# A change to a kernel

A Trainium2 kernel in raw Bass. Each change is traced through the code before it is run; then its result is given, and at the end why.

## The inputs

From the reference program:

~~~python
D_MODEL = 1024
BATCH = 1
SEQ = 512
DEPTH = 2
DEC_BATCH = 1
DEC_SEQ = 512
PAST_LEN = 128
N_MEM = 256
MEM_HEADS = 4
MEM_HEAD_DIM = 128
MEM_WIDTH = MEM_HEADS * MEM_HEAD_DIM
MLA_HEADS = 8
MLA_Q_RANK = 384
MLA_KV_RANK = 256
MLA_NOPE = 128
MLA_ROPE = 64
MLA_V = 128
MLA_QK = MLA_NOPE + MLA_ROPE
ROPE_THETA = 10000.0
SWA_HEADS = 16
SWA_KV_HEADS = 2
SWA_HEAD_DIM = 64
SWA_GROUP = SWA_HEADS // SWA_KV_HEADS
WINDOW = 128
BLOCK = 128
MIX_WIDTH = 1024
BRANCH_WIDTH = MIX_WIDTH + MEM_WIDTH
EPS = 1e-6
NEG = -1e30
N_A = (DEPTH + 1) // 2
N_B = DEPTH // 2
IN_A = MLA_Q_RANK + MLA_KV_RANK + MLA_ROPE + MEM_WIDTH + BRANCH_WIDTH
SPLIT_A = (MLA_Q_RANK, MLA_Q_RANK + MLA_KV_RANK, MLA_Q_RANK + MLA_KV_RANK + MLA_ROPE,
           MLA_Q_RANK + MLA_KV_RANK + MLA_ROPE + MEM_WIDTH)
SWA_Q_W = SWA_HEADS * SWA_HEAD_DIM
SWA_KV_W = SWA_KV_HEADS * SWA_HEAD_DIM
IN_B = SWA_Q_W + 2 * SWA_KV_W + MEM_WIDTH + BRANCH_WIDTH
kernel_name = 'hybrid_mla_swa_memory_encoder'
def setup_inputs(seed: int = 0) -> dict:
    key = jax.random.key(seed)
    ks = jax.random.split(key, 24)
    f32 = jnp.float32
    def nrm(k, shape, scale):
        return jax.random.normal(k, shape, f32) * scale
    def gain(k, shape):
        return 1.0 + 0.02 * jax.random.normal(k, shape, f32)
    return {
        'x_prompt': nrm(ks[0], (BATCH, SEQ, D_MODEL), 1.0),
        'x_sample': nrm(ks[1], (DEC_BATCH, DEC_SEQ, D_MODEL), 1.0),
        'mem_prompt': nrm(ks[2], (BATCH, N_MEM, D_MODEL), 1.0),
        'mem_sample': nrm(ks[3], (DEC_BATCH, N_MEM, D_MODEL), 1.0),
        'norm_in': gain(ks[4], (DEPTH, D_MODEL)),
        'w_out': nrm(ks[5], (DEPTH, BRANCH_WIDTH, D_MODEL), BRANCH_WIDTH ** -0.5),
        'mem_norm': gain(ks[6], (DEPTH, D_MODEL)),
        'w_mem_kv': nrm(ks[7], (DEPTH, D_MODEL, 2 * MEM_WIDTH), D_MODEL ** -0.5),
        'mem_q_norm': gain(ks[8], (DEPTH, MEM_HEAD_DIM)),
        'mem_k_norm': gain(ks[9], (DEPTH, MEM_HEAD_DIM)),
        'a_w_in': nrm(ks[10], (N_A, D_MODEL, IN_A), D_MODEL ** -0.5),
        'a_q_a_norm': gain(ks[11], (N_A, MLA_Q_RANK)),
        'a_w_q_b': nrm(ks[12], (N_A, MLA_Q_RANK, MLA_HEADS * MLA_QK), MLA_Q_RANK ** -0.5),
        'a_kv_a_norm': gain(ks[13], (N_A, MLA_KV_RANK)),
        'a_w_kv_b': nrm(ks[14], (N_A, MLA_KV_RANK, MLA_HEADS * (MLA_NOPE + MLA_V)), MLA_KV_RANK ** -0.5),
        'a_q_norm': gain(ks[15], (N_A, MLA_QK)),
        'a_k_norm': gain(ks[16], (N_A, MLA_QK)),
        'b_w_in': nrm(ks[17], (N_B, D_MODEL, IN_B), D_MODEL ** -0.5),
        'b_q_norm': gain(ks[18], (N_B, SWA_HEAD_DIM)),
        'b_k_norm': gain(ks[19], (N_B, SWA_HEAD_DIM)),
        'b_sink': nrm(ks[20], (N_B, SWA_HEADS), 0.5),
    }
def setup_inputs(seed=0):
    import zlib
    import numpy as np
    out = dict(_drawn_inputs(seed))
    spreads = {}
    factors = {'norm_in': 8.0,
     'mem_norm': 8.0,
     'mem_q_norm': 8.0,
     'mem_k_norm': 8.0,
     'a_q_a_norm': 8.0,
     'a_kv_a_norm': 8.0,
     'a_q_norm': 8.0,
     'a_k_norm': 8.0,
     'b_q_norm': 8.0,
     'b_k_norm': 8.0,
     'b_sink': 8.0}
    for name, (base, spread) in spreads.items():
        noise = np.random.default_rng([zlib.crc32(name.encode()), seed]).standard_normal(out[name].shape)
        drawn = base * np.exp(spread * noise) if base else spread * noise
        out[name] = __import__('jax').numpy.asarray(drawn.astype(out[name].dtype))
    for name, factor in factors.items():
        out[name] = (out[name] * factor).astype(out[name].dtype)
    return out
~~~

## The kernel

This version passes the check below. Parts that the changes do not touch are left out, as marked.

~~~python
import numpy as np
import concourse.bass as bass
from concourse import mybir
from concourse.alu_op_type import AluOpType as ALU
from contextlib import ExitStack
fp32 = mybir.dt.float32
fp32r = mybir.dt.float32r
ACT = mybir.ActivationFunctionType
AX = mybir.AxisListType.X
P = 128
GROUPS = 2
LAYERS = 2 * GROUPS
# ... lines 13 to 20 left out
QR, KVR, RO = 384, 256, 64
HA, NOPE, VD = 8, 128, 128
QK = NOPE + RO
# ... lines 24 to 27 left out
CH = 512
EPS = 1e-6
PAIRS = HA // 2
GAINS = ["in0", "in1", "mem0", "mem1", "mq0", "mq1", "mk0", "mk1", "qa", "kva", "qn", "kn", "bq", "bk"]
GAIN_W = [KD, KD, KD, KD, 1, 1, 1, 1, QR // P, KVR // P, 1, 1, 1, 1]
GAIN_AT = {n: sum(GAIN_W[:i]) for i, n in enumerate(GAINS)}
NGAIN = sum(GAIN_W)
# ... lines 35 to 50 left out
def plan():
# ... lines 52 to 62 left out
    def tile(tensor, idx, k, c0, width, lo, last, is_last):
        chunks.setdefault(last, []).append(len(tiles))
        tiles.append((tensor, idx, k, c0, width, lo, last if is_last else None))
    def chunk(names, tensor, idx, ks, c0, width, lo="dve"):
        take(names)
        for k in ks:
            tile(tensor, idx, k, c0, width, lo if isinstance(lo, str) else lo[k], names[-1], k == ks[-1])
# ... lines 70 to 95 left out
    for L in range(LAYERS):
# ... lines 97 to 121 left out
        if l == 0:
# ... lines 123 to 128 left out
            def a_proj(p, what):
                tensor, rows, width = ("qb", QR // P, 2 * QK) if what == "aQ" else ("kvb", KVR // P, CH)
                chunk(tokens(what, L, p), tensor, 0, range(rows), p * width, width)
# ... lines 132 to 135 left out
            take([("aT", L, 0, j) for j in range(6)])
# ... lines 137 to 139 left out
            for p in range(PAIRS):
# ... lines 141 to 156 left out
                if p + 1 < PAIRS:
                    take([("aT", L, p + 1, j) for j in range(6)])
# ... lines 159 to 161 left out
        else:
# ... lines 163 to 166 left out
            take([("bqT", L, 0), ("bkT", L, 0)])
            fill(stream, FILL["b_t"])
            take([("bS", L, 0, s) for s in range(len(SHARED))] + [("bqT", L, 1)])
# ... lines 170 to 173 left out
            for h in range(HB):
# ... lines 175 to 178 left out
                if h % 2 == 0 and h + 4 < HB:
                    take([("bqT", L, h // 2 + 2)])
                if h + 3 == HB // 2:
                    take([("bkT", L, 1)])
# ... lines 183 to 208 left out
def window(i):
    return max(0, i - 1), min(NT - 1, i + 1)
def span(i):
    return (window(i)[1] - window(i)[0] + 1) * P
PB = [[1280 * a + sum((window(j)[1] - window(j)[0] + 1) * P for j in range(i)) for i in range(NT)] for a in range(2)]
def trunk_kernel(nc, x, mem, w_a, w_b, w_out, w_mem, w_qb, w_kvb, gains, rope_gq, rope_gk, sink, cos, sin,
# ... lines 215 to 217 left out
    with ctx:
# ... lines 219 to 238 left out
        krT, _ = place("krT", [P, 2, 2, CH], fp32r)
        qT, o_qT = place("qT", [P, 3, 2, CH], fp32r)
# ... lines 241 to 258 left out
        gcol, _ = place("gcol", [P, NGAIN], fp32)
# ... lines 260 to 284 left out
        with ExitStack() as turn, ExitStack() as block_end:
# ... lines 286 to 303 left out
            hi_done = sem("hi_done")
# ... lines 305 to 327 left out
            def bank(use):
                return psum[USES[use][0]]
# ... lines 330 to 334 left out
                    return self.n[what]
            def full(use):
                return bank_full[USES[use][0]], USES[use][1]
            def read(use):
                return bank_read[USES[use][0]], USES[use][1]
            def store_y(eng, L):
                G = L // 2
                for c in range(2):
                    for i in range(NT):
                        eng.wait_ge(*read(("out", L, c, i)))
                        eng.dma_start(y[G, i * P:(i + 1) * P, c * CH:(c + 1) * CH],
                                      xs_of[:, G, i, c * CH:(c + 1) * CH]).then_inc(out_done, 16)
            def vacant(use):
                return bank_read[USES[use][0]], USES[use][1] - 1
            def tile_free(n):
                return full(TILES[n][6]) if TILES[n][6] is not None else (w_used, sum(t[6] is None for t in TILES[:n + 1]))
# ... lines 351 to 356 stand in the diff
            @block.sync
            def _(sp):
                count = Counts()
                def load_mem(L):
                    if L % 2 == 1:
                        sp.wait_ge(*full(("aS", L - 1, HA - 1, NT - 1)))
                        for h in range(2):
                            sp.dma_start(bias[:, h, :], alibi[h]).then_inc(bias_in[h], 16)
                    elif L > 0:
                        sp.wait_ge(*full(("bS", L - 1, HB - 1, len(SHARED) - 1)))
                    for j in range(NM):
                        sp.dma_start(mem_in[:, j, :], mem[L // 2, j * P:(j + 1) * P, :]).then_inc(mem_loaded[j], 16)
                def load_x(G):
                    for i in range(NT):
                        sp.dma_start(xs_of[:, G, i, :], x[G, i * P:(i + 1) * P, :]).then_inc(x_in[i], 16)
                def load_weights(lo, hi):
                    for n in range(lo, hi):
# ... lines 374 to 399 left out
            def _(act):
# ... lines 401 to 409 left out
                def hi(use, out, in_, gain=None, first=True):
                    if first:
                        act.wait_ge(*full(use))
                    act.activation(out, in_, ACT.Copy, scale=1.0 if gain is None else gain).then_inc(hi_done, 1)
                def square(use, in_, n):
                    act.wait_ge(*full(use))
# ... lines 416 to 421 left out
                def row_squares(rows, i):
                    if count("ssx") > 1:
                        act.wait_ge(ssx_ready, count.n["ssx"] - 1)
                    act.activation(sq_rows, rows[:, i, :], ACT.Square, accum_out=ss_x[:, i:i + 1]).then_inc(ssx_ready, 1)
                def exp_tile(use, in_, out, par, c, last=True):
                    ins = act.activation(out, in_, ACT.Exp, bias=nmax[:, par, c:c + 1], accum_out=psumx[:, par, c:c + 1])
                    if last:
                        ins.then_inc(read(use)[0], 1)
                def tanh(L, j):
                    act.wait_ge(*full(("gate", L, j)))
# ... lines 432 to 452 left out
                def memory_rows(L):
# ... lines 454 to 461 left out
                    for j in range(KD // 2):
                        use = ("memT", L, j)
                        for s in range(2):
                            k = 2 * j + s
                            hi(use, memT[:, 0, k, :], bank(use)[:, s * NMEM:(s + 1) * NMEM],
                               gcol[:, GAIN_AT[f"mem{L % 2}"] + k:GAIN_AT[f"mem{L % 2}"] + k + 1], first=s == 0)
                for dst, src in ((ident[:], ident_in), (gcol[:], gains)):
                    act.dma_start(dst, src).then_inc(first_in, 16)
                for L in range(LAYERS):
# ... lines 471 to 480 left out
                    for j in range(NM):
                        use = ("memV", L, j)
                        hi(use, v0[:, 0, 2 * j:2 * j + 2, :], bank(use)[:].rearrange("p (a b) -> p a b", a=2))
                    for k in range(KD):
                        use = ("xT", L, k)
                        hi(use, actT[:, k, :], bank(use)[:], gcol[:, GAIN_AT[f"in{l}"] + k:GAIN_AT[f"in{l}"] + k + 1])
# ... lines 487 to 497 left out
                    for j in range(MH // 2):
                        use = ("memKT", L, j)
                        hi(use, kT[:, 0, j, :], bank(use)[:], gcol[:, GAIN_AT[f"mk{l}"]:GAIN_AT[f"mk{l}"] + 1])
                    act.wait_ge(gains_ready, 3)
                    gm = gcol[:, GAIN_AT[f"mq{l}"]:GAIN_AT[f"mq{l}"] + 1]
                    def mem_q(m):
                        hi(("mqT", L, m), qT[:, m % 2, 0, :], bank(("mqT", L, m))[:], gm)
                    def mem_exp(m):
                        for j in range(2):
                            use = ("mS", L, m, j)
                            act.wait_ge(max_ready, max_count(L, 2 * m + j + 1))
                            for s in range(2):
                                c = 2 * j + s
                                exp_tile(use, bank(use)[:, s * NMEM:(s + 1) * NMEM],
                                         prob[:, (4 * (m % 2) + c) * NMEM:(4 * (m % 2) + c + 1) * NMEM], m % 2, c, last=s == 1)
# ... lines 513 to 517 left out
                    for m in range(MH):
# ... lines 519 to 521 left out
                        for kt in range(NM):
                            hi(("mPT", L, m, kt), probT[:, 0, 2 * (m % 2) + kt, :], bank(("mPT", L, m, kt))[:])
# ... lines 524 to 528 left out
                    if l == 0:
# ... lines 530 to 536 left out
                        for j in range(5):
                            a = GAIN_AT["qa"] + j
                            hi(("cT", L, j), cT[:, j, 0, :], bank(("cT", L, j))[:], gcol[:, a:a + 1])
                        fill(FILL["a_first_q"])
                        def a_q(p):
                            w_hi_to(CHUNKS["aQ", L, p, NT - 1][-1] + SPLIT)
                            for i in range(NT):
                                square(("aQ", L, p, i), bank(("aQ", L, p, i))[:, 0:2 * QK], 2 * QK)
                            w_hi_to(CHUNKS["aQ", L, p, NT - 1][-1] + SPLIT + 1)
                        def a_kv(p):
                            w_hi_to(CHUNKS["aKV", L, p, NT - 1][-1] + SPLIT)
                            for i in range(NT):
                                use = ("aKV", L, p, i)
                                kv = bank(use)[:].rearrange("p (h c) -> p h c", h=2)
                                square(use, kv[:, :, 0:NOPE], 2 * NOPE)
                                hi(use, vbuf[p % 2][:, 0, i, :].rearrange("p (h c) -> p h c", h=2), kv[:, :, NOPE:], first=False)
                            w_hi_to(CHUNKS["aKV", L, p, NT - 1][-1] + SPLIT + 1)
                        def a_t(p):
                            gq, gk = (gcol[:, GAIN_AT[n]:GAIN_AT[n] + 1] for n in ("qn", "kn"))
                            for j in range(2):
# ... lines 557 to 566 stand in the diff
                                act.wait_ge(max_ready, max_count(L, 2 * MH + NT * h + i + 1))
                                exp_tile(use, bank(use)[:], probS[:, i, :], h % 2, i)
                        def a_pt(h):
                            for k in range(NT):
                                hi(("aPT", L, h, k), probT[:, 0, k, :], bank(("aPT", L, h, k))[:])
                        a_q(0)
                        fill(FILL["a_first_kv"])
                        a_kv(0)
                        fill(FILL["a_first_t"])
                        a_t(0)
                        fill(FILL["a_gates"])
                        chunk_end()
                        for m in range(MH):
                            branch_hi(8 + m, ("mO", L, m))
                        for p in range(PAIRS):
                            if p > 0:
# ... lines 583 to 599 left out
                            fill(FILL["a_pt1"])
                            if p + 1 < PAIRS:
                                a_t(p + 1)
                            branch_hi(2 * p + 1, ("aO", L, 2 * p + 1))
                        fill(FILL["a_last"])
                        w_hi_to(FIRST["out", L, 0, NT - 1] + SPLIT)
                    else:
                        w_hi_to(FIRST["bQ", L, NT - 1] + SPLIT)
                        for i in range(NT):
                            use = ("bKV", L, i)
                            square(use, bank(use)[:, 0:KVB * HD], KVB * HD)
                            hi(use, v0[:, 0, i, :].rearrange("p (c a d) -> p c a d", c=KVB, a=2),
                               bank(use)[:, KVB * HD:2 * KVB * HD].rearrange("p (c d) -> p c d", c=KVB).unsqueeze(2)
                               .to_broadcast([P, KVB, 2, HD]), first=False)
                        w_hi_to(FIRST["bQ2", L, 0, 1] + SPLIT)
# ... lines 615 to 626 stand in the diff
                                hi(("bPT", L, h, s), windowT[h % 2][:, 0, part], bank(("bPT", L, h, s))[:, 0:part.stop - part.start])
                        def b_exp(h):
                            act.wait_ge(max_ready, max_count(L, 2 * MH + h + 1))
                            if h + 2 < HB:
                                act.dma_start(bias[:, h % 2, :], alibi[h + 2]).then_inc(bias_in[h % 2], 16)
                            act.activation(esink[:, h % 2, :], nmax[:, h % 2, :], ACT.Exp, bias=sinks[:, h:h + 1]).then_inc(esink_ready, 1)
                            for s, blocks in enumerate(SHARED):
                                for i in blocks:
                                    n, c = span(i), SHARED_AT[i][1]
                                    exp_tile(("bS", L, h, s), bank(("bS", L, h, s))[:, c:c + n],
                                             prob[:, PB[h % 2][i]:PB[h % 2][i] + n], h % 2, i, last=i == blocks[-1])
                        fill(FILL["b_q"])
                        b_q(0)
                        b_k(0)
                        fill(FILL["b_t"])
# ... lines 642 to 674 left out
            def _(dve):
# ... lines 676 to 687 left out
                def lo(use, out, in_, hi_part, gain=None, last=True, ahead=0):
                    dve.wait_ge(hi_done, count("hi") + ahead)
                    hi_part = hi_part.bitcast(fp32)
                    if gain is None:
                        ins = dve.tensor_tensor(out, in_, hi_part, ALU.subtract)
                    else:
                        ins = dve.scalar_tensor_tensor(out=out, in0=in_, scalar=gain, in1=hi_part, op0=ALU.mult, op1=ALU.subtract)
                    if last:
                        ins.then_inc(read(use)[0], 1)
# ... lines 697 to 705 left out
                def scale_heads(use, out, in_, r, last=True):
                    ins = dve.tensor_tensor(out, in_, r.unsqueeze(2).to_broadcast(list(in_.shape)), ALU.mult)
                    if last:
# ... lines 709 to 718 left out
                def row_norm(rows, i):
                    dve.wait_ge(rrx_ready, count("rrx"))
                    dve.tensor_scalar(xn[i], rows[:, i, :], rr_x[:, i:i + 1], None, ALU.mult).then_inc(xn_ready, 1)
# ... lines 722 to 726 left out
                def gated(use, j, rows=slice(0, P)):
                    dve.wait_ge(*full(use))
                    dve.scalar_tensor_tensor(out=gate[rows, j, :], in0=bank(use)[rows, :], scalar=0.5,
                                                          in1=gate[rows, j, :], op0=ALU.mult, op1=ALU.mult).then_inc(read(use)[0], 1)
# ... lines 731 to 744 left out
                def residual(L, q, b):
                    c, xs = PARTS[L % 2][q][0], xs_of[:, L // 2]
                    use = ("part", L, q, b)
                    dve.wait_ge(*full(use))
# ... lines 749 to 765 left out
                    return dve.reciprocal(rinv[:, par, :], total)
                def normalise(uses, par, tiles):
                    link(over_sum(uses, par))
                    for i, t in enumerate(tiles):
                        dve.tensor_scalar(t, t, rinv[:, par, i:i + 1], None, ALU.mult).then_inc(p_ready, 1)
                def memory_rows(L):
                    if L == 0:
                        for i in range(NM):
                            row_norm(mem_in, i)
                        w_lo_to(FIRST["memV", 0, NM - 1] + SPLIT)
                    else:
                        w_lo_to(FIRST["out", L - 1, 1, NT - 1] + SPLIT)
                    for j in range(KD // 2):
                        use = ("memT", L, j)
                        for s in range(2):
                            k = 2 * j + s
# ... lines 782 to 788 stand in the diff
                    dve.tensor_scalar(a, a, float(width) ** -0.5, None, ALU.mult).then_inc(gains_ready, 1)
                dve.wait_ge(gains_ready, 3)
                for L in range(LAYERS):
                    l, G = L % 2, L // 2
                    xs = xs_of[:, G]
                    if L == 0:
                        memory_rows(0)
                    w_lo_to(FIRST["memV", L, NM - 1] + SPLIT + 2)
                    dve.wait_ge(xn_ready, count.n["rrx"])
                    for i in range(NT):
                        row_norm(xs, i)
                        w_lo_to(FIRST["memV", L, NM - 1] + SPLIT + 3 + i)
                    w_lo_to(FIRST["memK", L, NM - 1] + SPLIT)
                    for j in range(NM):
                        use = ("memV", L, j)
                        lo(use, v0[:, 1, 2 * j:2 * j + 2, :], bank(use)[:].rearrange("p (a b) -> p a b", a=2),
                           v0[:, 0, 2 * j:2 * j + 2, :])
                    for k in range(KD):
                        use = ("xT", L, k)
                        lo(use, actT[:, KD + k, :], bank(use)[:], actT[:, k, :],
                           gcol[:, GAIN_AT[f"in{l}"] + k:GAIN_AT[f"in{l}"] + k + 1])
# ... lines 810 to 822 left out
                    for j in range(MH // 2):
                        use = ("memKT", L, j)
                        lo(use, kT[:, 1, j, :], bank(use)[:], kT[:, 0, j, :], gcol[:, GAIN_AT[f"mk{l}"]:GAIN_AT[f"mk{l}"] + 1])
                    gm = gcol[:, GAIN_AT[f"mq{l}"]:GAIN_AT[f"mq{l}"] + 1]
                    def mem_q(m):
                        lo(("mqT", L, m), qT[:, m % 2, 1, :], bank(("mqT", L, m))[:], qT[:, m % 2, 0, :], gm)
                    def mem_max(m):
                        for j in range(2):
                            use = ("mS", L, m, j)
                            dve.wait_ge(*full(use))
# ... lines 833 to 842 left out
                    for m in range(MH):
# ... lines 844 to 847 left out
                        for kt in range(NM):
                            lo(("mPT", L, m, kt), probT[:, 1, 2 * (m % 2) + kt, :], bank(("mPT", L, m, kt))[:],
# ... lines 850 to 856 left out
                    if l == 0:
# ... lines 858 to 874 left out
                        for j in range(5):
                            a = GAIN_AT["qa"] + j
                            lo(("cT", L, j), cT[:, j, 1, :], bank(("cT", L, j))[:], cT[:, j, 0, :], gcol[:, a:a + 1])
                        fill(FILL["a_first_q"])
                        def a_q(p):
# ... lines 880 to 885 left out
                            for i in range(NT):
                                use = ("aQ", L, p, i)
                                q = bank(use)[:, 0:2 * QK].rearrange("p (h d) -> p h d", h=2)
                                scale_heads(use, rope_in[:, i, :, :], q[:, :, NOPE:], rr[:, 2 * i:2 * i + 2], last=False)
                                scale_heads(use, q_st[:, i, 0:2 * NOPE].rearrange("p (h d) -> p h d", h=2), q[:, :, 0:NOPE],
                                            rr[:, 2 * i:2 * i + 2])
                        def a_kv(p):
                            w_lo_to(CHUNKS["aKV", L, p, NT - 1][-1] + SPLIT)
                            for i in range(NT):
# ... lines 895 to 898 left out
                                lo(use, v[:, 1, i, :].rearrange("p (h c) -> p h c", h=2), kv[:, :, NOPE:],
                                   v[:, 0, i, :].rearrange("p (h c) -> p h c", h=2), last=False)
                            dve.wait_ge(sq_read, count.n["sq"])
                            sv = ss[:, 0:2 * NT].rearrange("p (t h) -> p t h", h=2)
                            dve.tensor_tensor(sv, sv, ss_kr[:].unsqueeze(2).to_broadcast([P, NT, 2]), ALU.add).then_inc(ss_ready, 1)
                            w_lo_to(CHUNKS["aKV", L, p, NT - 1][-1] + SPLIT + 1)
                            wait_rr()
                            for i in range(NT):
                                use = ("aKV", L, p, i)
                                kv = bank(use)[:].rearrange("p (h c) -> p h c", h=2)
                                scale_heads(use, k_st[:, i, 0:2 * NOPE].rearrange("p (h d) -> p h d", h=2), kv[:, :, 0:NOPE],
                                            rr[:, 2 * i:2 * i + 2])
                        def a_t(p):
                            gq, gk = (gcol[:, GAIN_AT[n]:GAIN_AT[n] + 1] for n in ("qn", "kn"))
                            for j in range(2):
# ... lines 914 to 923 stand in the diff
                                dve.wait_ge(*full(use))
                                dve.tensor_reduce(nmax[:, h % 2, i:i + 1], bank(use)[:], AX, ALU.max, negate=True).then_inc(max_ready, 1)
                        def a_p(h):
                            normalise([("aS", L, h, i) for i in range(NT)], h % 2, [probS[:, i, :] for i in range(NT)])
                        def a_pt(h):
                            for k in range(NT):
                                lo(("aPT", L, h, k), probT[:, 1, k, :], bank(("aPT", L, h, k))[:], probT[:, 0, k, :])
                        a_q(0)
                        fill(FILL["a_first_kv"])
                        a_kv(0)
                        fill(FILL["a_first_t"])
                        a_t(0)
                        fill(FILL["a_gates"])
                        chunk_end()
                        for p in range(PAIRS):
# ... lines 939 to 965 left out
                    else:
                        w_lo_to(FIRST["bQ", L, NT - 1] + SPLIT)
                        for i in range(NT):
                            sums(KVB * HD, KVB, ss[:, i * KVB:(i + 1) * KVB])
                            use = ("bKV", L, i)
                            lo(use, v0[:, 1, i, :].rearrange("p (c a d) -> p c a d", c=KVB, a=2),
                               bank(use)[:, KVB * HD:2 * KVB * HD].rearrange("p (c d) -> p c d", c=KVB).unsqueeze(2)
                               .to_broadcast([P, KVB, 2, HD]),
                               v0[:, 0, i, :].rearrange("p (c a d) -> p c a d", c=KVB, a=2), last=False)
                        w_lo_to(FIRST["bQ", L, NT - 1] + SPLIT + 1)
                        wait_rr()
                        for i in range(NT):
                            for a in range(2):
                                scale_heads(("bKV", L, i), ks_b[:, i, :, a, :],
                                            bank(("bKV", L, i))[:, 0:KVB * HD].rearrange("p (c d) -> p c d", c=KVB),
                                            rr[:, i * KVB:(i + 1) * KVB], last=a == 1)
                        after = FIRST["bQ2", L, 0, 1] + SPLIT
                        w_lo_to(after)
                        norm([("bQ", L, i) for i in range(NT)], CH, CH // HD,
# ... lines 985 to 997 stand in the diff
                                part = slice(SHARED_FROM[s], SHARED_FROM[s + 1])
                                lo(("bPT", L, h, s), windowT[h % 2][:, 1, part], bank(("bPT", L, h, s))[:, 0:part.stop - part.start],
                                   windowT[h % 2][:, 0, part])
                        def b_max(h):
                            dve.wait_ge(bias_in[h % 2], 16 * (HB // 2 * G + h // 2 + 1))
                            for s, blocks in enumerate(SHARED):
                                dve.wait_ge(*full(("bS", L, h, s)))
                                for i in blocks:
                                    scores = bank(("bS", L, h, s))[:, SHARED_AT[i][1]:SHARED_AT[i][1] + span(i)]
                                    c0 = (window(i)[0] - i + 1) * P
                                    ins = dve.tensor_tensor_reduce(out=scores, in0=scores, in1=bias[:, h % 2, c0:c0 + span(i)],
                                                                   scale=1.0, scalar=-3.0e38, op0=ALU.add, op1=ALU.max,
                                                                   accum_out=mx[:, h % 2, i:i + 1])
                            link(ins)
                            dve.tensor_scalar(nmax[:, h % 2, :], mx[:, h % 2, :], sinks[:, h:h + 1], -1.0, ALU.max, ALU.mult).then_inc(max_ready, 1)
# ... lines 1013 to 1026 left out
                        for h in range(HB):
# ... lines 1028 to 1036 left out
                            gated(("bO", L, h), h // 2, slice(64 * (h % 2), 64 * (h % 2) + 64))
# ... lines 1038 to 1048 left out
                    for c in range(2):
# ... lines 1050 to 1053 left out
                        for i in range(NT):
                            use = ("out", L, c, i)
                            dve.wait_ge(*full(use))
# ... lines 1057 to 1061 left out
            def _(pool):
# ... lines 1063 to 1079 left out
                def rows(tiles):
# ... lines 1081 to 1091 left out
                def rotate(out, src, a, shape):
                    H = RO // 2
# ... lines 1094 to 1097 left out
                    first = (slice(None),) * (len(shape) - 1) + (slice(0, H),)
                    second = (slice(None),) * (len(shape) - 1) + (slice(H, RO),)
                    nc.gpsimd.tensor_tensor(out, src, cosT, ALU.mult)
                    nc.gpsimd.tensor_tensor(tmp[first], src[second], sinT[first], ALU.mult)
                    ins = nc.gpsimd.tensor_tensor(tmp[second], src[first], sinT[second], ALU.mult)
# ... lines 1103 to 1108 left out
                for L in range(LAYERS):
                    l, G = L % 2, L // 2
                    rows(range(NM))
                    w_lo(FIRST["memV", L, NM - 1] + 3)
                    for i in range(NT):
                        rows([i])
# ... lines 1115 to 1118 left out
                    if L == 0:
                        H = RO // 2
# ... lines 1121 to 1169 left out
                    else:
                        def b_p(h):
                            tiles = []
                            for i in range(NT):
                                n = (window(i)[1] - window(i)[0] + 1) * P
# ... lines 1175 to 1190 left out
                        for h in range(HB):
                            for j in SPLIT_MEM_AT.get(h, ()):
                                branch_lo(j)
                            if h + 2 < HB:
                                b_p(h + 2)
                            if h in LATE_Q:
                                late_scale(*LATE_Q[h])
                            for j in SPLIT_AT.get(h, ()):
                                branch_lo(j)
                        for j in SPLIT_AT[HB]:
                            branch_lo(j)
            @block.tensor
            def _(pe):
                count = Counts()
                def mm3(out, lhs, rhs, start, stop, skip=False):
# ... lines 1206 to 1211 stand in the diff
                        width = TILES[n][4]
                        pe.wait_ge(*tile_split(n))
                        w = (w_hi[:, n % SPLIT, 0:width], w_lo_t[:, n % SPLIT, 0:width])
                        for j, use in enumerate(uses):
                            if k == 0:
                                pe.wait_ge(*vacant(use))
                            lhs, rhs = operands(k, j, w)
                            ins = mm3(outs(use), lhs, rhs, k == 0, k == rows - 1)
                            if k == rows - 1:
                                ins.then_inc(full(use)[0], 1)
                        if k < rows - 1:
                            ins.then_inc(w_used, 1)
                def cols(w, j):
                    return tuple(x[:, j * P:(j + 1) * P] for x in w)
                def hT(k, i=None):
                    s = slice(0, T) if i is None else slice(i * P, (i + 1) * P)
# ... lines 1228 to 1233 left out
                def transposes(use, blocks, last=True, n=P):
                    for c, src in enumerate(blocks):
                        ins = nc.tensor.transpose(bank(use)[:, c * P:(c + 1) * P], src, ident[:])
                    if last:
                        ins.then_inc(full(use)[0], 1)
                def fill(n):
                    for _ in range(n):
# ... lines 1241 to 1245 left out
                        for b, use in enumerate(names):
                            if is_first:
                                pe.wait_ge(*vacant(use))
                            if names[0][0] == "gate":
                                ins = mm3(bank(use)[:], cols(w, b), hT(k), is_first, is_last)
                            elif names[0][0] == "bQ2":
                                for s in range(2):
                                    ins = mm3(bank(use)[:, s * NARROW:(s + 1) * NARROW], hT(k, 2 * b + s),
                                              w, is_first and s == 0, is_last and s == 1, skip=True)
                            else:
                                for s in range(2):
                                    rows = slice((2 * b + s) * P, (2 * b + s + 1) * P)
                                    ins = mm3(bank(use)[:, s * NARROW:(s + 1) * NARROW], (actT[:, k, rows], brlo[:, k, rows]),
                                              w, is_first and s == 0, is_last and s == 1, skip=True)
                            if is_last:
                                ins.then_inc(full(use)[0], 1)
                        if not is_last:
                            ins.then_inc(w_used, 1)
                def memory_rows(L):
                    for j in range(KD // 2):
                        pe.wait_ge(*vacant(("memT", L, j)))
                    for i in range(NM):
                        pe.wait_ge(xn_ready, count("xn"))
                        for k in range(KD):
# ... lines 1270 to 1272 left out
                            if i == NM - 1 and k % 2 == 1:
                                ins.then_inc(full(use)[0], 1)
                pe.wait_ge(first_in, 32)
                for L in range(LAYERS):
# ... lines 1277 to 1285 left out
                    for features in (range(KD - NM), range(KD - NM, KD)):
                        for i in range(NT):
                            if features[0] == 0:
                                pe.wait_ge(xn_ready, count("xn"))
                            for k in features:
# ... lines 1291 to 1294 left out
                                if i == NT - 1:
                                    ins.then_inc(full(use)[0], 1)
# ... lines 1297 to 1312 left out
                    def mem_s(m):
                        pe.wait_ge(*read(("mqT", L, m)))
                        pe.wait_ge(*read(("memKT", L, m // 2)))
                        for j in range(2):
                            use = ("mS", L, m, j)
                            pe.wait_ge(*vacant(use))
                            for s in range(2):
                                i = 2 * j + s
                                ins = mm3(bank(use)[:, s * NMEM:(s + 1) * NMEM],
                                          tuple(qT[:, m % 2, a, i * P:(i + 1) * P] for a in range(2)),
                                          tuple(kT[:, a, m // 2, (m % 2) * NMEM:(m % 2 + 1) * NMEM] for a in range(2)), True, True)
                            ins.then_inc(full(use)[0], 1)
                    def mem_pv(m):
# ... lines 1326 to 1338 left out
                        for kt in range(NM):
                            pe.wait_ge(*read(("mPT", L, m, kt)))
                            ins = mm3(bank(use)[:],
                                      tuple(v0[:, a, 2 * kt + m // 2, (m % 2) * MD:(m % 2 + 1) * MD] for a in range(2)),
                                      tuple(probT[:, a, 2 * (m % 2) + kt, :] for a in range(2)), kt == 0, kt == NM - 1)
                        ins.then_inc(full(use)[0], 1)
# ... lines 1345 to 1354 left out
                    if l == 0:
# ... lines 1356 to 1365 left out
                        def a_proj(p, what):
                            j0, rows, width = (0, QR // P, 2 * QK) if what == "aQ" else (QR // P, KVR // P, CH)
                            for j in range(rows):
                                pe.wait_ge(*read(("cT", L, j0 + j)))
                            project([(what, L, p, i) for i in range(NT)], rows,
                                    lambda k, i, w: (tuple(cT[:, j0 + k, a, i * P:(i + 1) * P] for a in range(2)), w),
                                    lambda use: bank(use)[:, 0:width])
                        def a_t(p):
                            for i in range(NT):
                                pe.wait_ge(*read(("aQ", L, p, i)))
                                pe.wait_ge(*read(("aKV", L, p, i)))
                            pe.wait_ge(q_rope, PAIRS * G + p + 1)
                            pe.wait_ge(k_rope, PAIRS * G + p + 1)
                            for j, (st, c) in enumerate(((q_st, 0), (q_st, 1), (k_st, 0), (k_st, 1), (q_st, 2), (k_st, 2))):
                                pe.wait_ge(*vacant(("aT", L, p, j)))
                                transposes(("aT", L, p, j), [st[:, i, c * P:(c + 1) * P] for i in range(NT)])
                        def a_s(h):
                            p, s = h // 2, h % 2
                            for j in (s, 2 + s, 4, 5):
                                pe.wait_ge(*read(("aT", L, p, j)))
                            for i in range(NT):
                                use = ("aS", L, h, i)
# ... lines 1388 to 1395 stand in the diff
                                use = ("aPT", L, h, k)
                                pe.wait_ge(*vacant(use))
                                transposes(use, [probS[:, i, k * P:(k + 1) * P] for i in range(NT)])
                        def a_o(h):
                            use = ("aO", L, h)
                            pe.wait_ge(*vacant(use))
                            v = vbuf[(h // 2) % 2]
                            for k in range(NT):
                                pe.wait_ge(*read(("aPT", L, h, k)))
                                ins = mm3(bank(use)[:], tuple(v[:, a, k, (h % 2) * VD:(h % 2 + 1) * VD] for a in range(2)),
                                          tuple(probT[:, a, k, :] for a in range(2)), k == 0, k == NT - 1)
                            ins.then_inc(full(use)[0], 1)
                        a_proj(0, "aQ")
                        fill(FILL["a_first_kv"])
                        a_proj(0, "aKV")
# ... lines 1411 to 1436 left out
                    else:
                        tok_chunk([("bKV", L, i) for i in range(NT)], 2 * KVB * HD)
                        tok_chunk([("bQ", L, i) for i in range(NT)], CH)
                        def b_q(j):
                            if j < 4:
                                for i in range(NT):
                                    pe.wait_ge(*read(("bQ", L, i)))
                            else:
                                pe.wait_ge(late_q, 8 * G + (4 if j < 6 else 8))
                            pe.wait_ge(*vacant(("bqT", L, j)))
                            transposes(("bqT", L, j), [qs_b[:, i, j * P:(j + 1) * P] for i in range(NT)])
                        def b_k(c):
                            for i in range(NT):
                                pe.wait_ge(*read(("bKV", L, i)))
                            pe.wait_ge(*vacant(("bkT", L, c)))
                            transposes(("bkT", L, c), [ks_b[:, i, c, :, :].rearrange("p a d -> p (a d)") for i in range(NT)])
                        def b_s(h):
                            pe.wait_ge(*read(("bqT", L, h // 2)))
                            pe.wait_ge(*read(("bkT", L, h // (HB // KVB))))
                            for s, blocks in enumerate(SHARED):
                                use = ("bS", L, h, s)
# ... lines 1458 to 1467 stand in the diff
                                use = ("bPT", L, h, s)
                                pe.wait_ge(*vacant(use))
                                parts = []
                                for k in blocks:
                                    for i in range(window(k)[0], window(k)[1] + 1):
                                        a = PB[h % 2][i] + (k - window(i)[0]) * P
                                        parts.append(prob[:, a:a + P])
                                pe.wait_ge(p_pool, pool_count(L, NT * (MH + h) + i + 1))
                                transposes(use, parts)
                        def b_o(h):
                            use = ("bO", L, h)
                            pe.wait_ge(*vacant(use))
                            c = h // (HB // KVB)
                            order = [k for blocks in SHARED for k in blocks]
                            for k in order:
                                lo_q, hi_q = window(k)
                                s, col = SHARED_AT[k]
                                pe.wait_ge(*read(("bPT", L, h, s)))
                                ins = mm3(bank(use)[:, lo_q * P:(hi_q + 1) * P],
                                          tuple(v0[:, a, k, c * P:(c + 1) * P] for a in range(2)),
                                          tuple(windowT[h % 2][:, a, SHARED_FROM[s] + col:SHARED_FROM[s] + col + span(k)]
                                                for a in range(2)), k == order[0], k == order[-1], skip=True)
                            ins.then_inc(full(use)[0], 1)
# ... lines 1491 to 1558 left out
~~~

## The check

Each version is built for the chip and then run in the instruction-level simulator with its race detector on. The run must end, and the outputs must be finite and agree with the reference within bounds. A version can fail by a data race, a semaphore race, a deadlock, NaN or inf, wrong values, a read of memory that it has not written, or a refusal by the build. The simulator fills memory that was never written with NaN and refuses most reads of bytes that still belong to an earlier tile.

## Change 1, to the kernel above

~~~diff
--- before.py
+++ after.py
@@ -351,6 +351,8 @@
             def tile_split(n):
                 eng = TILES[n][5]
                 return w_lo_dve if eng == "dve" else w_lo_pool, sum(t[5] == eng for t in TILES[:n + 1])
+            def half(a):
+                return slice(64 * a, 64 * a + 64)
             def late_heads(c, b):
                 return qs_b[:, 2 * b:2 * b + 2, CH + c * NARROW:CH + (c + 1) * NARROW]
             block = block_end.enter_context(nc.Block())
@@ -557,10 +559,12 @@
                                 hi(("aT", L, p, j), qT[:, j, 0, :], bank(("aT", L, p, j))[:], gq)
                             for j in range(2):
                                 hi(("aT", L, p, 2 + j), kT[:, 0, j, :], bank(("aT", L, p, 2 + j))[:], gk)
-                            hi(("aT", L, p, 4), qT[:, 2, 0, :], bank(("aT", L, p, 4))[:])
                             for j in range(2):
-                                hi(("aT", L, p, 5), krT[64 * j:64 * j + 64, 0, j, :],
-                                   bank(("aT", L, p, 5))[64 * j:64 * j + 64, :], first=j == 0)
+                                hi(("aT", L, p, 4), qT[half(j), 2, j, :], bank(("aT", L, p, 4))[half(j), :], first=j == 0)
+                            for to in (0, 1):
+                                for j in range(2):
+                                    hi(("aT", L, p, 5), krT[half(j ^ to), 0, j, :], bank(("aT", L, p, 5))[half(j), :],
+                                       first=to == 0 and j == 0)
                         def a_exp(h):
                             for i in range(NT):
                                 use = ("aS", L, h, i)
@@ -615,12 +619,11 @@
                         for i in range(NT):
                             square(("bQ", L, i), bank(("bQ", L, i))[:], CH)
                         def b_q(j):
-                            hi(("bqT", L, j), qT[:, j % 3, 0, :], bank(("bqT", L, j))[:], gcol[:, GAIN_AT["bq"]:GAIN_AT["bq"] + 1])
+                            for a in range(2):
+                                hi(("bqT", L, j), qT[half(a), j % 3, a, :], bank(("bqT", L, j))[half(a), :],
+                                   gcol[half(a), GAIN_AT["bq"]:GAIN_AT["bq"] + 1], first=a == 0)
                         def b_k(c):
-                            for a in range(2):
-                                rows = slice(64 * a, 64 * a + 64)
-                                hi(("bkT", L, c), krT[rows, 0, a, :], bank(("bkT", L, c))[rows, :],
-                                   gcol[rows, GAIN_AT["bk"]:GAIN_AT["bk"] + 1], first=a == 0)
+                            hi(("bkT", L, c), krT[:, 0, 0, :], bank(("bkT", L, c))[:], gcol[:, GAIN_AT["bk"]:GAIN_AT["bk"] + 1])
                         def b_pt(h):
                             for s in range(len(SHARED)):
                                 part = slice(SHARED_FROM[s], SHARED_FROM[s + 1])
@@ -782,7 +785,8 @@
                             lo(use, memT[:, 1, k, :], bank(use)[:, s * NMEM:(s + 1) * NMEM], memT[:, 0, k, :],
                                gcol[:, GAIN_AT[f"mem{L % 2}"] + k:GAIN_AT[f"mem{L % 2}"] + k + 1], last=s == 1, ahead=1 - s)
                 dve.memset(mhalf[:], -0.5).then_inc(mhalf_set, 1)
-                dve.memset(krT[:].bitcast(fp32), 0.0)
+                for s in range(2):
+                    dve.memset(krT[half(1 - s), 1, s, :].bitcast(fp32), 0.0)
                 dve.wait_ge(first_in, 32)
                 for n, columns, width in (("mq0", 2, MD), ("qn", 1, QK), ("bq", 1, HD)):
                     a = gcol[:, GAIN_AT[n]:GAIN_AT[n] + columns]
@@ -914,10 +918,13 @@
                                 lo(("aT", L, p, j), qT[:, j, 1, :], bank(("aT", L, p, j))[:], qT[:, j, 0, :], gq)
                             for j in range(2):
                                 lo(("aT", L, p, 2 + j), kT[:, 1, j, :], bank(("aT", L, p, 2 + j))[:], kT[:, 0, j, :], gk)
-                            lo(("aT", L, p, 4), qT[:, 2, 1, :], bank(("aT", L, p, 4))[:], qT[:, 2, 0, :])
                             for j in range(2):
-                                rows = slice(64 * j, 64 * j + 64)
-                                lo(("aT", L, p, 5), krT[rows, 1, j, :], bank(("aT", L, p, 5))[rows, :], krT[rows, 0, j, :], last=j == 1)
+                                lo(("aT", L, p, 4), qT[half(1 - j), 2, j, :], bank(("aT", L, p, 4))[half(j), :],
+                                   qT[half(j), 2, j, :], last=j == 1)
+                            for j in range(2):
+                                lo(("aT", L, p, 5), krT[half(j), 1, j, :], bank(("aT", L, p, 5))[half(j), :],
+                                   krT[half(j), 0, j, :], last=j == 1, ahead=2 * j)
+                            count("hi", 2)
                         def a_max(h):
                             for i in range(NT):
                                 use = ("aS", L, h, i)
@@ -985,13 +992,12 @@
                              lambda use: bank(use)[:].rearrange("p (h d) -> p h d", d=HD),
                              lambda i: qs_b[:, i, 0:CH].rearrange("p (h d) -> p h d", d=HD), after)
                         def b_q(j):
-                            lo(("bqT", L, j), qT[:, j % 3, 1, :], bank(("bqT", L, j))[:], qT[:, j % 3, 0, :],
-                               gcol[:, GAIN_AT["bq"]:GAIN_AT["bq"] + 1])
+                            for a in range(2):
+                                lo(("bqT", L, j), qT[half(1 - a), j % 3, a, :], bank(("bqT", L, j))[half(a), :],
+                                   qT[half(a), j % 3, a, :], gcol[half(a), GAIN_AT["bq"]:GAIN_AT["bq"] + 1], last=a == 1)
                         def b_k(c):
-                            for a in range(2):
-                                rows = slice(64 * a, 64 * a + 64)
-                                lo(("bkT", L, c), krT[rows, 1, a, :], bank(("bkT", L, c))[rows, :], krT[rows, 0, a, :],
-                                   gcol[rows, GAIN_AT["bk"]:GAIN_AT["bk"] + 1], last=a == 1)
+                            lo(("bkT", L, c), krT[:, 0, 1, :], bank(("bkT", L, c))[:], krT[:, 0, 0, :],
+                               gcol[:, GAIN_AT["bk"]:GAIN_AT["bk"] + 1])
                         dve.wait_ge(tables_in, 16 * 5)
                         def b_pt(h):
                             for s in range(len(SHARED)):
@@ -1206,6 +1212,9 @@
                     nc.tensor.matmul(out, lhs[0], rhs[0], start=start, stop=False, skip_group_check=skip)
                     nc.tensor.matmul(out, lhs[0], rhs[1], start=False, stop=False, skip_group_check=skip)
                     return nc.tensor.matmul(out, lhs[1], rhs[0], start=False, stop=stop, skip_group_check=skip)
+                def mm2(out, lhs, rhs, start):
+                    nc.tensor.matmul(out, lhs, rhs[0], start=start, stop=False)
+                    return nc.tensor.matmul(out, lhs, rhs[1], start=False, stop=True)
                 def project(uses, rows, operands, outs):
                     for k in range(rows):
                         n = CHUNKS[uses[-1]][k]
@@ -1388,8 +1397,8 @@
                                 pe.wait_ge(*vacant(use))
                                 mm3(bank(use)[:], tuple(qT[:, s, a, i * P:(i + 1) * P] for a in range(2)),
                                     tuple(kT[:, a, s, :] for a in range(2)), True, False)
-                                mm3(bank(use)[:], tuple(qT[:, 2, a, i * P:(i + 1) * P] for a in range(2)),
-                                             tuple(krT[:, a, s, :] for a in range(2)), False, True).then_inc(full(use)[0], 1)
+                                mm2(bank(use)[:], qT[:, 2, s, i * P:(i + 1) * P],
+                                    tuple(krT[:, a, s, :] for a in range(2)), False).then_inc(full(use)[0], 1)
                         def a_pt(h):
                             pe.wait_ge(p_ready, NT * (HA * G + h + 1))
                             for k in range(NT):
@@ -1458,10 +1467,8 @@
                                 pe.wait_ge(*vacant(use))
                                 for i in blocks:
                                     c = SHARED_AT[i][1]
-                                    ins = mm3(bank(use)[:, c:c + span(i)],
-                                              tuple(qT[:, (h // 2) % 3, a, i * P:(i + 1) * P] for a in range(2)),
-                                              tuple(krT[:, a, h % 2, window(i)[0] * P:(window(i)[1] + 1) * P] for a in range(2)),
-                                              True, True)
+                                    ins = mm2(bank(use)[:, c:c + span(i)], qT[:, (h // 2) % 3, h % 2, i * P:(i + 1) * P],
+                                              tuple(krT[:, 0, a, window(i)[0] * P:(window(i)[1] + 1) * P] for a in range(2)), True)
                                 ins.then_inc(full(use)[0], 1)
                         def b_pt(h):
                             for s, blocks in enumerate(SHARED):
~~~

### Trace

1. The diff by hunk.
- `half(a)` gives partitions 0:64 or 64:128.
- ACT `a_t`: bank aT4 goes to `qT[half(j), 2, j, :]` in two copies, bank aT5 to `krT[half(j ^ to), 0, j, :]` in four; `hi_done` gains 6 instead of 3.
- ACT `b_q`: two copies into `qT[half(a), j % 3, a, :]`; `b_k`: one copy into `krT[:, 0, 0, :]`.
- DVE start: the memset of all `krT` shrinks to `krT[half(1 - s), 1, s, :]`.
- DVE `a_t`: lo of aT4 into `qT[half(1 - j), 2, j, :]`, lo of aT5 into `krT[half(j), 1, j, :]`, `ahead=2 * j`, `count("hi", 2)`.
- DVE `b_q`: lo into `qT[half(1 - a), j % 3, a, :]`; `b_k`: lo into `krT[:, 0, 1, :]`.
- PE: new `mm2`, used in `a_s` and `b_s`.

2. Arithmetic of layer a. For head s, `qT[:, 2, s]` holds q hi on half(s) and q lo on half(1-s). `krT[:, 0, s]` holds k hi on both halves (to=0 writes half(s), to=1 half(1-s)). `krT[:, 1, s]` holds k lo on half(s) and zero on half(1-s). The first matmul of `mm2` gives qhi·khi + qlo·khi, the second qhi·klo + qlo·0. These are the three products of `mm3`. Flags: `mm3(..., True, False)` opens the group, `mm2(..., False)` closes it with `stop=True`.

3. Do the zeros survive? Layer a writes index 1 only at `krT[half(j), 1, j, :]`. Layer b now writes only `krT[:, 0, 0, :]` and `krT[:, 0, 1, :]`. So at L=2 the zero halves are still those of the memset, and `krT[:, 0, *]`, overwritten by layer b, is rewritten on both halves by the four copies. Every byte that `mm2` reads has a writer.

4. Arithmetic of layer b. `ks_b` is written twice (`for a in range(2): scale_heads(..., ks_b[:, i, :, a, :]`), so bank bkT holds the same k on both halves. For head h, `qT[:, (h // 2) % 3, h % 2]` holds hi on one half, lo on the other. The two matmuls give (qhi+qlo)·khi and (qhi+qlo)·klo, one extra small lo·lo term, which is part of the true product. Each block starts with `start=True` and finishes before the next block starts, so cleared written-bits lose no sum.

5. `hi_done` counts in layer b. `b_q`: ACT 2 increments, DVE 2 `lo` calls (was 1 and 1). `b_k`: 1 and 1 (was 2 and 2). The totals agree.

6. PSUM bank in `b_q`. Let c be the count before. ACT issues copy a=0 (bank partitions 0:64, c+1) and copy a=1 (64:128, c+2). DVE lo a=0 waits c+1 and reads partitions 0:64 while ACT may read 64:128. The Trainium skill, page "PSUM — Partial Sum Buffer", states that two engines collide on one bank and quadrant, and run clean on different quadrants of one bank. Halves 0:64 and 64:128 cover quadrants 0-1 and 2-3, disjoint. Lo a=1 waits c+2, after both copies. The release `read(use)` comes from lo a=1, so the bank is freed after both ACT reads. aT4 has the identical shape with j for a, and closes by the same counts.

7. `hi_done` in `a_t`. Let c be the count after the four copies of aT0 to aT3. ACT increments:
- c+1, c+2: aT4, j=0 and j=1.
- c+3: to=0, j=0, reads aT5 partitions 0:64, writes `krT[0:64, 0, 0]`.
- c+4: to=0, j=1, reads 64:128, writes `krT[64:128, 0, 1]`.
- c+5: to=1, j=0, reads 0:64, writes `krT[64:128, 0, 0]`.
- c+6: to=1, j=1, reads 64:128, writes `krT[0:64, 0, 1]`.

DVE waits by `dve.wait_ge(hi_done, count("hi") + ahead)`: aT4 at c+1 and c+2; aT5 j=0 at c+3+0; aT5 j=1 at c+4+2 = c+6. Then `count("hi", 2)` lifts the DVE count from c+4 to c+6, provided `Counts` takes a step argument; its signature is among the lines left out. The totals match, so no deadlock arises here.

8. SBUF side of aT5. Lo j=0 reads `krT[0:64, 0, 0]`, written at c+3; lo j=1 reads `krT[64:128, 0, 1]`, written at c+4. PE waits `read(("aT", L, p, 5))`, raised by lo j=1 after c+6, which covers all four hi copies.

9. PSUM side of aT5. Does anything order lo j=0 against copy c+5? Lo j=0 reads `bank(("aT", L, p, 5))[0:64, :]` once `hi_done` reaches c+3. Copy c+5 reads the same bank, the same partitions 0:64, all 512 columns. `hi` waits only `if first`, and `first=to == 0 and j == 0` is false for it; ACT waits on no DVE semaphore between c+3 and c+5. DVE does not wait for c+5 before lo j=0, as `ahead` is 0 there. The two reads are unordered. The same PSUM page states that a ScalarE read against a VectorE read on one bank and quadrant raised the collision error on every execute, with wrong data for the readers. In time the overlap is plausible too: lo j=0 starts after c+3, and c+5 follows one 512-column copy later. The passing code shows the intended guard in `memory_rows`: `ahead=1 - s` holds the first lo until ACT has finished with the bank. Here the pair is open from L=0, p=0, and again on every pair p at L=0 and L=2.

10. Operands that change partitions. Copies c+5 and c+6 read 0:64 and write 64:128, or the reverse; the lo of aT4 and `b_q` do likewise. All starts are 0 or 64 with 64 partitions. In each lo the SBUF input and the pointer gain start on the same half as the PSUM input; only one tensor input is SBUF, so the two-quadrant hang pattern does not arise, and the start-partition comparison described in the Trainium skill, page "VectorE: DVE Perf Modes", covers SBUF inputs, which agree here. On an output that starts on another half than its input, the Trainium skill does not say; this stays a small open risk of refusal.

11. Write-after-read and neighbours. `qT[:, 2]`, `qT[:, j % 3]` and `krT[:, 0]` are written at the same program points as before, over byte ranges those points already covered, except `krT[half(1-j), 0, j]`, read in layer a only by the score matmuls that also read the other half. The ordering against those matmuls runs through `full(use)` of the later transposes, since PE matmuls complete in order. The two memsets touch disjoint bytes, and no lo writes them. No wait was removed, and no space grows.

12. Weighing. Values, counts and initialisation close. The fault found is step 9: an ACT read and a DVE read of one PSUM bank and quadrants with no ordering edge, present on every schedule and first met in `a_t(0)` of layer 0. A refusal over the partition-shifting operands or the `count` argument would come earlier but has no printed support. A detector that ignores read pairs would let the version pass. The forecast is a PSUM bank conflict reported as a data race.

Verdict before the run: it fails with a data race (chance of passing: 24 in 100).

### Result

The version failed with a data race.

~~~text
PsumBankConflict: PSUM bank conflict (core 0): DVE READ(bank2) and the earlier Activation READ(bank2) both use PSUM bank 2, partitions 0-31, and nothing orders them: the earlier instruction is Activation instruction #192 and engine DVE is only synchronized with Activation instructions through #190.
Prior Instruction I-1699 : ACT Activation out=[dt.float32r@krT_60_set+131072:[[2048, 64], [1, 512]]] in=[dt.float32@bank2_set:[[512, 64], [1, 512]], 0, 1, 0] func=ActivationFunctionType.Copy  update:S[hi_done]++1
Current Instruction I-5221 : DVE TensorTensor wait:S[hi_done]>=48 out=[dt.float32r@krT_60_set+1024:[[2048, 64], [1, 512]]] in=[dt.float32@bank2_set:[[512, 64], [1, 512]], dt.float32@krT_60_set:[[2048, 64], [1, 512]]] op=AluOpType.subtract 
~~~

## Trying a fix

Step 9 found this: DVE I-5221 is lo j=0 of aT5 (wait `hi_done` >= 48, c+3), and Activation #192 (I-1699) is copy c+5; DVE is synchronized only through #190. Lo j=0 must wait c+5, the last ACT read of partitions 0:64; no other printed place repeats this.

~~~diff
--- before.py
+++ after.py
@@ -924,5 +924,5 @@
                             for j in range(2):
                                 lo(("aT", L, p, 5), krT[half(j), 1, j, :], bank(("aT", L, p, 5))[half(j), :],
-                                   krT[half(j), 0, j, :], last=j == 1, ahead=2 * j)
+                                   krT[half(j), 0, j, :], last=j == 1, ahead=2)
                             count("hi", 2)
                         def a_max(h):
~~~

With `ahead=2`, lo j=0 waits c+5 and lo j=1 still c+6. Copy c+6 may overlap lo j=0, but it reads the other two quadrants and writes `krT[0:64, 0, 1]`, which that lo does not touch. No count or release moves, and ACT waits for neither lo inside the group, so no deadlock follows. The risk left is a later fault in layer b or in a tensor sharing the space of `qT`. Chance of passing: 86 in 100.

The patched version passed the check.

The run confirms that `ahead=2` closes the read pair, that `count("hi", 2)` still balances, and that the risks named in the forecast caused no failure here; the patched version was not run on a chip. It cures the fault and keeps the whole change. It gives up the overlap of lo j=0 with ACT copies c+4 and c+5, and keeps the one with c+6, which reads other quadrants. No other printed place needs mending.

## Why change 1 failed

The rule is in the Trainium skill, page "PSUM — Partial Sum Buffer": two engines on one bank and quadrant collide, reads against reads included. Before the change each half of the bank was copied once, so each lo waited for the sole ACT reader of its half. By that page, overlap on a chip raises `PSUM_COLLISION`, and the colliding readers mostly get wrong data (not run).

The trace in hindsight. Step 9 decided it and holds, with the real pair of reads. Step 7 rested on the left-out `Counts` signature, and step 11 on ordering lines partly left out. The patched version keeps `count("hi", 2)` and the partition-shifting operands of step 10, so the build and simulator accept both; the chip is not run. The message also settles step 12's doubt: the detector flags read pairs. The trace named no second fault, and the run showed none.

To carry over. When a change adds an access to a PSUM bank and quadrant that another engine also uses, a read beside a read included, check that a wait orders each pair of accesses from the two engines, one way or the other. Where the VectorE wait is to order them, as here, its semaphore value must cover every ScalarE access of that bank and quadrant that does not itself wait for the VectorE instruction, not just the copy whose SBUF output it consumes.
